# A change to a kernel

A Trainium2 kernel in raw Bass. Each change is traced through the code before it is run; then its result is given, and at the end why.

## The inputs

From the reference program:

~~~python
D_MODEL = 1024
BATCH = 1
SEQ = 512
DEPTH = 1
RET_HEADS = 4
RET_QK_DIM = 128
RET_V_DIM = 256
RET_CHUNK = 128
RET_QK_WIDTH = RET_HEADS * RET_QK_DIM
RET_V_WIDTH = RET_HEADS * RET_V_DIM
ROPE_BASE = 10000.0
SGU_GROUPS = 4
SGU_GROUP_DIM = 256
SGU_CHUNK = 128
SGU_WIDTH = SGU_GROUPS * SGU_GROUP_DIM
IN_WIDTHS = (RET_QK_WIDTH, RET_QK_WIDTH, RET_V_WIDTH, RET_V_WIDTH, SGU_WIDTH, SGU_WIDTH, D_MODEL, D_MODEL)
IN_WIDTH = 7168
IN_SPLITS = (512, 1024, 2048, 3072, 4096, 5120, 6144)
PEER_HEADS = 8
PEER_N_KEYS = 128
PEER_N_EXPERTS = PEER_N_KEYS * PEER_N_KEYS
PEER_KEY_DIM = 256
PEER_HALF = PEER_KEY_DIM // 2
PEER_TOPK = 16
PEER_TOKEN_BLOCK = 128
N_MOD = 6
EPS = 1e-6
_first_inputs = first_inputs
_narrow_inputs = first_inputs
DEPTH_2 = 2
CTX_LEN = 256
GRID_W = 64
BLOCK = 128
WINDOW = 128
NEG_INF = -1e30
H_A = 8
HKV_A = 2
G_A = H_A // HKV_A
HD_A = 64
SCALE_A = HD_A ** -0.5
H_B = 8
Q_LORA = 384
KV_LORA = 256
NOPE_B = 64
ROPE_B = 32
V_B = 64
W_C = 512
def setup_inputs(seed=0):
    out = dict(first_inputs(seed))
    for name, value in second_inputs(seed + 1).items():
        if name != "x":
            out[name + "_2"] = value
    return out
def setup_inputs(seed=0):
    import zlib
    import numpy as np
    out = dict(_drawn_inputs(seed))
    spreads = {}
    factors = {'c_2': 2.751,
     'ctx_2': 42.282,
     'c_ctx_2': 41.87,
     'b_mod_2': 8.0,
     'g_pre_2': 8.0,
     'g_post_2': 8.0,
     'sink_2': 8.0,
     'g_qa_2': 64.0,
     'w_qb_2': 37.139,
     'g_kva_2': 64.0,
     'w_kvb_2': 36.604,
     'conv_w_2': 2.753}
    for name, (base, spread) in spreads.items():
        noise = np.random.default_rng([zlib.crc32(name.encode()), seed]).standard_normal(out[name].shape)
        drawn = base * np.exp(spread * noise) if base else spread * noise
        out[name] = jnp.asarray(drawn.astype(out[name].dtype))
    for name, factor in factors.items():
        out[name] = (out[name] * factor).astype(out[name].dtype)
    return out
~~~

## The kernel

This version passes the check below. Parts that the changes do not touch are left out, as marked.

~~~python
import numpy as np
import concourse.bass as bass
from concourse import mybir
from contextlib import ExitStack
P = 128
D = 1024
T = 512
C = 256
A = T + C
KD = D // P
TX, TA = T // P, A // P
EPS = 1e-6
# ... lines 13 to 16 left out
LAYERS = 2
# ... lines 18 to 24 left out
RING = 8
QUAD, QUADS = 32, 4
SPREAD = (1, 2, 3, 0)
SLOTS = 4
# ... lines 29 to 35 left out
TB = 16
# ... lines 37 to 42 stand in the diff
AHEAD, STEP, WIDE = 11, 7, 7
# ... lines 44 to 74 left out
CONSTS = [("ident", 128), ("perm128", 128), ("permA", 128), ("iota128", 128)]
# ... lines 76 to 81 left out
        self.jobs, self.by_key, self.ranks = [], {}, {"A": 0, "V": 0}
        self.chunks, self.free, self.chunk_at = [], [], {}
        self.splits, self.split_at, self.split_of, self.limit, self.look = [], {}, {}, np.inf, LOOK
        self.summing, self.mods, self.in_bank = {}, [None] * MODS0, {}
    def chunk(self, key, what, split=True):
        n = len(self.chunks)
        self.chunk_at[key] = n
# ... lines 89 to 97 left out
    def job(self, key, owner, frees=(), bank=None):
        j = Job()
        j.key, j.owner, j.fill, j.rank = key, owner, len(self.jobs), self.ranks[owner]
        j.bank = j.fill % RING if bank is None else bank
        j.before = self.in_bank.get(j.bank)
# ... lines 103 to 106 left out
        assert key not in self.by_key
        self.by_key[key] = j
# ... lines 109 to 123 left out
def make_plan():
    p = Plan()
    def lin(key, what, owner, n, cols=("x",)):
        for f in range(n):
            p.chunk((key, f), (*what, f))
            for c in cols:
                p.job((key, f, c), owner, [(key, f)] if c == cols[-1] else [])
    def rows(key, what, owner, beside, means=False):
        for pair in range(4):
# ... lines 133 to 140 left out
    def spreads(key):
        for g in SPREAD:
            p.job((*key, "to", g), "V" if g in SPREAD[2:] else "A")
# ... lines 144 to 174 left out
    for name, at in (("g_ret", 2048), ("u", 3072)):
# ... lines 176 to 185 left out
    for gate, at, name in (("gate_a", 5120, "ret_out"), ("gate_b", 6144, "sgu_out")):
# ... lines 187 to 228 left out
    for l in range(LAYERS):
        upd = l < LAYERS - 1
# ... lines 231 to 238 left out
        p.job((("latkv", l), 0, "c"), "A")
# ... lines 240 to 247 stand in the diff
        p.job(("krb", l, "c"), "A")
        if l == 0:
            latents("lat", "qlb", 0)
# ... lines 251 to 256 stand in the diff
        p.limit += QL - 1 + l
# ... lines 258 to 382 left out
        for f in range(4):
            for name, owner in (("cc", "A"), ("uc", "V"), ("bc", "V"), ("zc", "A")):
# ... lines 385 to 390 stand in the diff
            for f in range(8):
                p.look = LOOK + (f >= 6)
                p.chunk((("wo", l), f), ("w_o", l, f))
# ... lines 394 to 396 left out
                if f == 1:
                    spreads(("post", l, "c"))
                if f == 3:
                    p.job(("pre", l + 1, "c"), "A")
# ... lines 401 to 410 stand in the diff
    return p
class Counts:
    def __init__(self, eng, plan):
        self.eng, self.plan = eng, plan
        self.made, self.taken, self.last = {}, {}, None
    def at(self, sem, value):
        assert value > 0
        return value
    def inc(self, sem):
        self.made[sem.name] = self.made.get(sem.name, 0) + 1
        self.last = sem
        return 1
    def own(self):
        return self.last, self.at(self.last, self.made[self.last.name])
    def next(self, sem, n=1):
        self.taken[sem.name] = self.taken.get(sem.name, 0) + n
        return self.at(sem, self.taken[sem.name])
    def filling(self, filled, key):
        return self.at(filled, self.plan.by_key[key].fill + 1)
    def reading(self, sem, key):
        return self.at(sem, self.plan.by_key[key].rank + 1)
    def loaded(self, w_loaded, n):
        return w_loaded[n % SLOTS], 16 * (n // SLOTS + 1)
    def emptied(self, filled, v_used, n):
        c = self.plan.splits[n - SLOTS]
        return (v_used, self.plan.summing[c]) if c in self.plan.summing else (filled, self.plan.free[c])
def build(nc, plan, d, out):
    f32, u32, i32 = mybir.dt.float32, mybir.dt.uint32, mybir.dt.int32
# ... lines 439 to 444 stand in the diff
    ctx = ExitStack()
    with ctx:
        def sb(name, shape, dt=f32):
            return ctx.enter_context(nc.sbuf_tensor(name, shape, dt))
        vec = sb("vec", [P, NVEC])
        consts = {n: sb(n, [P, w]) for n, w in CONSTS}
# ... lines 451 to 457 left out
        post = sb("post", [P, LAYERS, 2, KD])
        rt0 = -(-nc.sbuf_base // 32) * 32
        rt = sb("rt", [P, A])
        rk = sb("rk", [P, A])
        cond = nc.alloc_sbuf_tensor_at("cond", [P, D], f32, offset=rt0 + 4 * T)
        tab = sb("tab", [P, 4096])
# ... lines 464 to 471 left out
        def place(name, at, *dims, dt=f32):
            assert at + int(np.prod(dims)) <= POOL, name
            return nc.alloc_sbuf_tensor_at(name, [P, *dims], dt, offset=pool0 + 4 * at)
        WR = place("WR", 0, SLOTS, KD, P)
        WH, WL = place("WH", 4096, SLOTS, KD, P, dt=f32r), place("WL", 8192, SLOTS, KD, P, dt=f32r)
        X0 = 12288
        bank = [ctx.enter_context(nc.psum_tensor(f"bank{b}", [P, 512], f32)) for b in range(RING)]
        def sem(name):
            return ctx.enter_context(nc.semaphore(name))
        filled = sem("filled")
        act_read, dve_read = sem("act_read"), sem("dve_read")
        act_step, dve_step = sem("act_step"), sem("dve_step")
# ... lines 484 to 500 left out
        sgu_loaded, sub_loaded, out_done = sem("sgu_loaded"), sem("sub_loaded"), sem("out_done")
# ... lines 502 to 519 left out
        t_full, t_hi, t_split = sem("t_full"), sem("t_hi"), sem("t_split")
        x_kept, x_back = sem("x_kept"), sem("x_back")
        res_ready = sem("res_ready")
# ... lines 523 to 529 left out
        cr_ready, ch_high, ch_ready = sem("cr_ready"), sem("ch_high"), sem("ch_ready")
# ... lines 531 to 536 stand in the diff
        def col(t, tt):
            return t[:, tt * P:(tt + 1) * P]
# ... lines 539 to 589 left out
        H2 = {"x": (Hxh, Hxl), "c": (Hch, Hcl)}
        B0 = X0 + 12288
        X2 = place("X2", B0 + 14336, KD, A)
# ... lines 593 to 613 left out
        y2h, y2l = place("y2h", B0 + 3072, 4, A, dt=f32r), place("y2l", B0 + 6144, 4, A, dt=f32r)
        SG, SG2 = place("SG", B0 + 19200, 2, A), place("SG2", B0 + 6144, 2, A)
        C1, ZP = place("C1", B0 + 15360, 2, A), place("ZP", B0 + 16896, 2, A + 4)
# ... lines 617 to 622 stand in the diff
                for n_, t_ in (("A", SrowA), ("B", SrowB))}
# ... lines 624 to 632 left out
        def own_cols(c):
            return slice(0, T if c == "x" else C)
# ... lines 635 to 637 left out
        def _(sp):
# ... lines 639 to 704 left out
            for c in range(2, NK):
                load(v0 + c)
                if c == XT_FROM:
                    sp.wait_ge(filled, k.filling(filled, ("U", NK - 1)))
                    sp.wait_ge(xt_stored, 16)
                if 0 <= c - XT_FROM < 2 * KD and (c - XT_FROM) % 2 == 0:
                    j = (c - XT_FROM) // 2
                    sp.dma_start(X1[:, j, :], xt_dram[:, j, :]).then_inc(xt_back, 16)
# ... lines 713 to 715 left out
                if 2 <= t < NK // KPT and part < GATE_PARTS:
# ... lines 717 to 722 stand in the diff
            pool.wait_ge(sgu_loaded, 64)
            nc.gpsimd.affine_select(out=ws, in_=ws, pattern=[[0, 4], [1, P]], compare_op=ALU.is_ge,
                                           fill=0.0, base=0, channel_multiplier=-1).then_inc(ws_ready, k.inc(ws_ready))
# ... lines 726 to 758 left out
        def _(pe):
# ... lines 760 to 764 left out
            def halves(key):
                n = plan.split_at[key]
                pe.wait_ge(w_split, k.at(w_split, n + 1))
                return WH[:, n % SLOTS, :, :], WL[:, n % SLOTS, :, :]
            def three(a, b):
                return [(a[0], b[0]), (a[1], b[0]), (a[0], b[1])]
# ... lines 771 to 780 left out
                def calls(b):
                    for n, (a, r) in enumerate(pairs):
                        if tiles is not None and n % per == 0:
                            pe.wait_ge(tiles, k.next(tiles))
                        yield nc.tensor.matmul(b[0:rows, out_cols], a, r, start=n == 0, stop=n == len(pairs) - 1)
# ... lines 786 to 798 left out
            def linear(key, chunk, src, cols, rows=P, tiles=None):
                wh, wl = halves(chunk)
                pairs = []
                for j in range(KD):
                    pairs += three((wh[:, j, 0:rows], wl[:, j, 0:rows]), [h[:, j, cols] for h in src])
                product(key, slice(0, cols.stop - cols.start), pairs, rows, tiles, 3)
# ... lines 805 to 821 left out
            def two_chunks(parts, src, cols):
                banks = []
                for key, _ in parts:
                    before = plan.by_key[key].before
                    free = act_read if before.owner == "A" else dve_read
                    pe.wait_ge(free, k.reading(free, before.key))
                    banks.append(bank[plan.by_key[key].bank][:, 0:cols.stop - cols.start])
                for tiles in ((0, 1, 2), (3, 4, 5), (6, 7)):
                    for i, (_, chunk) in enumerate(parts):
                        wh, wl = halves(chunk)
                        for j in tiles:
                            if i == 0:
                                pe.wait_ge(t_split, k.next(t_split))
                            for n, (a, r) in enumerate(three((wh[:, j, :], wl[:, j, :]), [h[:, j, cols] for h in src])):
# ... lines 836 to 841 stand in the diff
            H1 = (Hh, Hl)
            def token_rows(key, means=None):
                for pair in range(4):
# ... lines 845 to 848 left out
                    s0 = plan.split_at[(key, 2 * pair)] % SLOTS
# ... lines 850 to 855 left out
            def sum_squares(key, src, n, w, ready=sq_ready):
                q = w // QUADS
                def calls(b):
# ... lines 859 to 865 left out
            def spread_norm(key, r_, w):
                pe.wait_ge(norm_ready, k.next(norm_ready))
                for g in SPREAD:
                    p0 = slice(QUAD * g, QUAD * (g + 1))
                    product((*key, "to", g), slice(0, w // QUADS), [(ones[p0, :], r_[p0, 0:w // QUADS])])
# ... lines 871 to 878 left out
                def calls(b):
                    for i in range(KD):
                        p0 = QUAD * (i % QUADS)
                        yield nc.tensor.matmul(b[p0:p0 + QUAD, 0:256], cvec[:, i, :], wvec[j][:, i, :],
                                               start=i < QUADS, stop=i >= KD - QUADS)
# ... lines 884 to 886 left out
                def calls(b):
                    for i in range(2):
                        yield nc.tensor.matmul(b[:, i:i + 1], mrow[:, j % 2, i * P:(i + 1) * P], V("fold"),
                                               start=True, stop=True)
# ... lines 891 to 912 left out
                    def calls(b, h=h, e=e):
                        for jt in range(TX):
                            yield nc.tensor.matmul(
                                b[:, jt * P:T], Vr[:, jt, h * RET_DV + e * P:h * RET_DV + (e + 1) * P],
                                ST[:, h % 2, jt, jt * P:T], start=jt == 0, stop=jt == TX - 1)
# ... lines 918 to 949 left out
                def calls(b, f=f):
                    for n in range(TX):
                        yield nc.tensor.matmul(col(b, n), SV[:, n, f * P:(f + 1) * P], ws[:, f // 2, :],
                                               start=True, stop=True)
# ... lines 954 to 976 left out
                        def calls(b, half=half):
                            for j in range(4):
                                yield nc.tensor.transpose(col(b, j), col(XW[:, 4 * half + j, :], SPARSE),
                                                          consts["ident"][:, :])
# ... lines 981 to 983 left out
                    def calls(b, f=f - 1):
                        for t in range(TX):
                            yield nc.tensor.matmul(col(b, t), col(Q2[:, f % 2, :], t), sub[:, f, :],
                                                   start=True, stop=True)
# ... lines 988 to 993 left out
                def calls(b):
                    for t in range(4):
                        yield nc.tensor.matmul(col(b, t), hotB[:, n % HOTS, t, :], hotA[:, n % HOTS, t, :],
                                               start=True, stop=True)
# ... lines 998 to 1000 left out
                def calls(b):
                    for n, src in enumerate((kk1, kk2, gg)):
                        yield nc.tensor.transpose(col(b, n), src.rearrange("p a b -> p (a b)"), consts["ident"][:, :])
# ... lines 1004 to 1027 left out
                nc.tensor.transpose(bank[sums[dd].bank][:, TN:T], acc[:, 0, dd * P:(dd + 1) * P], consts["ident"][:, :])\
                    .then_inc(filled, 1)
            def first_sums():
# ... lines 1031 to 1037 left out
                for n, j in enumerate(V_ORDER):
                    pe.wait_ge(sq_ready, k.next(sq_ready))
                    on = dict(start=n == 0, stop=n == KD - 1)
                    for g in range(QUADS):
                        last = nc.tensor.matmul(bp[QUAD * g:QUAD * (g + 1), 0:q], gw[:, j, :],
                                                X2W[:, j, g * q:(g + 1) * q], **on)
                    if n == KD - 1:
                        last.then_inc(filled, 1)
                    for g in range(QUADS):
                        last = nc.tensor.matmul(bf[QUAD * g:QUAD * (g + 1), 0:q], ones[:, 0:QUAD],
                                                X2W[:, j, g * q:(g + 1) * q], **on)
                    if n == KD - 1:
                        last.then_inc(filled, 1)
            for l in range(LAYERS):
                upd = l < LAYERS - 1
                xc = ("x", "c") if upd else ("x",)
                def latent(key, f, c):
                    linear(((key, l), f, c), ((key, l), f), H2[c], own_cols(c))
                def rotary_key(c):
# ... lines 1057 to 1066 stand in the diff
                if l == 0:
# ... lines 1068 to 1073 stand in the diff
                    for _ in values_c:
                        pass
                def queries_a():
                    for i in range(6):
# ... lines 1078 to 1082 left out
                        if i:
                            f = KEY_FIRST[i - 1]
                            pe.wait_ge(act_read, k.reading(act_read, ("qa", l, f, "x")))
# ... lines 1086 to 1092 left out
                        def calls(b, tiles=tiles, c=c):
                            for n, t in enumerate(tiles):
                                vt = col(vT[:, 0, :], t) if upd or c == "x" else col(vc, t - TX)
                                yield nc.tensor.transpose(col(b, n), vt, consts["ident"][:, :])
# ... lines 1097 to 1103 left out
                            def calls(b, t0=t0, t1=t1):
                                for t in range(t0, t1):
                                    yield nc.tensor.transpose(col(b, t - t0), col(Srow[kind][u % 4], t),
                                                              consts["ident"][:, :])
# ... lines 1108 to 1134 left out
                            pe.wait_ge(act_read, k.reading(act_read, ("T", "A", l, 2 * j + 1, 1 if len(tiles) > 4 else 0)
                                                           if j else ("vat", l, "c")))
                            def calls(b, j=j, tiles=tiles):
                                for n_, t in enumerate(tiles):
                                    for s in range(2):
                                        r_ = slice(HDA * s, HDA * (s + 1))
                                        yield nc.tensor.matmul(b[r_, 0:P], vA[:, t, r_], PTA[j % 2][:, s, n_, :],
                                                               start=n_ == 0, stop=n_ == len(tiles) - 1)
# ... lines 1143 to 1179 left out
                            pe.wait_ge(act_read, k.reading(act_read, ("T", "B", l, 2 * j + 1, 1 if len(tiles) > 4 else 0)))
# ... lines 1181 to 1196 left out
                            def calls(bk, c=c, f=f):
                                for n_, t in enumerate(range(0, TX) if c == "x" else range(TX, TA)):
                                    yield nc.tensor.transpose(col(bk, n_), col(spread_at(f), t),
                                                              consts["ident"][:, :])
# ... lines 1201 to 1247 left out
                for f in range(4):
# ... lines 1249 to 1254 stand in the diff
                    q = n_ // QUADS
                    def calls(b):
                        for n, (tile, ready) in enumerate(((OS[:, 0, xcols(c)], os_summed), (OS[:, KD - 1, xcols(c)], sq_ready))):
                            pe.wait_ge(ready, k.next(ready))
                            for g in range(QUADS):
                                yield nc.tensor.matmul(b[QUAD * g:QUAD * (g + 1), 0:q], ones[:, 0:QUAD],
                                                       tile[:, g * q:(g + 1) * q], start=n == 0, stop=n == 1)
                    fill(("post", l, c), calls)
                if upd:
                    two_chunks([((("woc", l), f, "c"), (("woc", l), f)) for f in range(2)], H2["c"], own_cols("c"))
# ... lines 1265 to 1275 stand in the diff
                        spread_norm(("post", l, "c"), rt[:, T:A], C)
                    if upd and f == 3:
# ... lines 1278 to 1290 stand in the diff
        def _(act):
            k = Counts(act, plan)
            dma = act.dma_start
            dma(vec[:, :], d["vec"][:, :]).then_inc(vec_loaded, 16)
            def high(n):
                c = plan.splits[n]
                act.wait_ge(*k.loaded(w_loaded, c))
                if n >= SLOTS:
                    act.wait_ge(*k.emptied(filled, v_used, n))
# ... lines 1300 to 1311 left out
            def filled_at(key):
                ahead(key)
                return k.filling(filled, key)
# ... lines 1315 to 1317 left out
            def out_of(key, dst, src_cols, func=ACT.Copy, rows=P, **kw):
                act.wait_ge(filled, filled_at(key))
                j = plan.by_key[key]
                assert j.owner == "A" and k.made.get(act_read.name, 0) == j.rank, key
                src = src_cols(bank[j.bank]) if callable(src_cols) else bank[j.bank][0:rows, src_cols]
                act.activation(dst, src, func, **kw).then_inc(act_read, k.inc(act_read))
# ... lines 1324 to 1327 left out
            def root(key, r_, w, n):
                out_of(key, r_[:, 0:w // QUADS], slice(0, w // QUADS), ACT.Sqrt,
                       scale=QUAD * QUAD / n, bias=epsq[:, 0:1])
            def spread_norm(key, r_, w):
                q = w // QUADS
                for g in SPREAD[:2]:
                    out_of((*key, "to", g), r_[:, g * q:(g + 1) * q], slice(0, q))
# ... lines 1335 to 1511 left out
            for c in range(NK):
# ... lines 1513 to 1520 left out
                if c == 24:
# ... lines 1522 to 1526 left out
                    dma(X2[:, 4:KD, T:A], d["ctx"][:, 4:KD, :]).then_inc(ctx_loaded, 16)
# ... lines 1528 to 1531 left out
            dma(tab[:, 0:4 * T + 3 * P], d["tab2"][:, :]).then_inc(tab2_loaded, 16)
            act.wait_ge(filled, k.filling(filled, ("V", KD - 1)))
            dma(X2[:, 0:4, T:A], d["ctx"][:, 0:4, :]).then_inc(rest_loaded, 16)
# ... lines 1535 to 1537 left out
            for l in range(LAYERS):
                upd = l < LAYERS - 1
                xc = ("x", "c") if upd else ("x",)
# ... lines 1541 to 1546 stand in the diff
                           scale=QUAD * QUAD / D, bias=epsx[:, 0:1])
                    root(("final",), rk, T, D)
                    latent("latkv", 1, "c")
                else:
                    for j in range(KD):
                        act.wait_ge(res_ready, k.next(res_ready))
                        square(X2, X2W, j, T)
                        if j == 1:
# ... lines 1555 to 1566 stand in the diff
                        out_of(("va", l, "c"), vc, slice(0, C))
# ... lines 1568 to 1576 left out
                def rows_out(kind, us, j):
                    if j >= 2:
                        act.wait_ge(filled, filled_at(("Y", kind, l, j - 2)))
                    for s in range(2):
                        u = 2 * j + s
                        tiles = us[u][3] - us[u][2] + 2
# ... lines 1583 to 1711 left out
                for f in range(5):
                    if f < 4:
# ... lines 1714 to 1717 left out
                        for c in xc:
                            out_of(("zc", l, f, c), C2[:, f % 2, xcols(c)], slice(0, T if c == "x" else C), ACT.Silu)
# ... lines 1720 to 1725 stand in the diff
                for f in range(8):
# ... lines 1727 to 1733 left out
                def projected(key, f, c, last):
                    n_ = T if c == "x" else C
                    act.wait_ge(filled, filled_at(key))
                    act.activation(OS[:, f, xcols(c)], bank[plan.by_key[key].bank][:, 0:n_], ACT.Square)\
                        .then_inc(sq_ready if last else os_ready, k.inc(sq_ready if last else os_ready))
                    out_of(key, OF[:, f, xcols(c)], slice(0, n_), ACT.Identity,
                           scale=post[:, l, 0 if c == "x" else 1, f:f + 1])
                if upd:
                    for f in range(8):
                        projected((("woc", l), f, "c"), f, "c", f == KD - 1)
                        if f == 0:
# ... lines 1745 to 1755 stand in the diff
                        spread_norm(("post", l, "c"), rt[:, T:A], C)
                    if upd and f == 2:
                        for j in BACK_ORDER:
                            act.wait_ge(resc_ready, k.next(resc_ready))
                            act.activation(X2W[:, j, T:A], X2[:, j, T:A], ACT.Square).then_inc(sq_ready, k.inc(sq_ready))
                    if upd and f == 3:
                        root(("pre", l + 1, "c"), rt[:, T:A], C, D)
                    if upd and f == 4:
                        spread_norm(("pre", l + 1, "c"), rt[:, T:A], C)
# ... lines 1765 to 1778 stand in the diff
            v = nc.vector
            v1 = v.scalar_tensor_tensor
            def low(n):
                dve.wait_ge(w_hi, k.at(w_hi, n + 1))
                if n >= SLOTS:
                    dve.wait_ge(*k.emptied(filled, v_used, n))
# ... lines 1785 to 1826 left out
            def bank_of(key):
                ahead(key)
                dve.wait_ge(filled, k.filling(filled, key))
                j = plan.by_key[key]
                assert j.owner == "V" and k.made.get(dve_read.name, 0) == j.rank, key
                return bank[j.bank]
# ... lines 1833 to 1850 left out
            def inverted(key, r_, w):
                dve.wait_ge(act_read, act_at(key))
                v.reciprocal(r_[:, 0:w // QUADS], r_[:, 0:w // QUADS]).then_inc(norm_ready, k.inc(norm_ready))
            def spread_norm(key, r_, w):
                q = w // QUADS
                for g in SPREAD[2:]:
                    v.tensor_copy(r_[:, g * q:(g + 1) * q], bank_of((*key, "to", g))[:, 0:q])\
                        .then_inc(dve_read, k.inc(dve_read))
                dve.wait_ge(*k.own())
                dve.wait_ge(act_read, act_at((*key, "to", SPREAD[1])))
# ... lines 1861 to 2286 left out
            for l in range(LAYERS):
# ... lines 2288 to 2332 left out
                            v.tensor_tensor_reduce(Srow["A"][u % 4][:, at:at + n_], b[:, 0:n_], add, -HDA ** -0.5, bound,
                                                   ALU.add, ALU.min,
                                                   least[:, qb, h:h + 1] if part else firsts[:, u % 8:u % 8 + 1])\
# ... lines 2336 to 2431 left out
                def branch(b):
# ... lines 2433 to 2435 left out
                    for f in range(4):
                        dve.wait_ge(act_read, act_at((("z", b, l), f, xc[-1])))
# ... lines 2438 to 2440 left out
                        for c in xc:
                            n_ = T if c == "x" else C
                            v.tensor_tensor(yT[:, f, xcols(c)], bank_of(("yt", b, l, f, c))[:, 0:n_],
                                            yT[:, f, xcols(c)], ALU.mult).then_inc(dve_read, k.inc(dve_read))
# ... lines 2445 to 2450 stand in the diff
                v.tensor_tensor(QH[NOPE:QKB, 0, 0:T], b[QKB:P, :], sinB[QKB:P, :], ALU.mult)\
# ... lines 2452 to 2460 left out
                inverted(("qn", l), rt, w)
                spread_norm(("qn", l), rt, w)
# ... lines 2463 to 2469 stand in the diff
                attend_a()
                branch(0)
                for f in range(4):
# ... lines 2473 to 2477 left out
                    for c, z0, n_ in spans:
                        dve.wait_ge(act_read, act_at(("cc", l, f, c)))
# ... lines 2480 to 2518 left out
                def residual(f, c, done):
                    v.tensor_tensor(OF[:, f, xcols(c)], OF[:, f, xcols(c)], rt[:, xcols(c)], ALU.mult)\
                        .then_inc(dve_step, k.inc(dve_step))
                    dve.wait_ge(*k.own())
                    v.tensor_tensor(X2[:, f, xcols(c)], X2[:, f, xcols(c)], OF[:, f, xcols(c)], ALU.add)\
                        .then_inc(done, k.inc(done))
                added = {}
                if upd:
# ... lines 2527 to 2533 stand in the diff
                    if upd and f == 1:
                        spread_norm(("post", l, "c"), rt[:, T:A], C)
                        dve.wait_ge(x_back, k.at(x_back, 16 * (l + 1)))
                    if upd and f in (1, 2):
                        for j in BACK_ORDER[4 * (f - 1):4 * f]:
                            if j == 0:
                                dve.wait_ge(first_back, 16)
# ... lines 2541 to 2546 left out
                            scaled_c(l + 1, j)
# ... lines 2548 to 2561 stand in the diff
def lay_chunk(what, a):
    kind, rest = what[0], what[1:]
# ... lines 2564 to 2568 left out
    if kind in ("w_in", "w_ret_out", "w_sgu_out", "w_out", "peer_w_q"):
        at = rest[0] + rest[1] * P
        return tiles_of(a[kind][0][:, at:at + P])
    if kind == "in2":
        at = rest[1] + (rest[2] * P if len(rest) > 2 else 0)
# ... lines 2574 to 2613 left out
def swap(n, half, at=0):
# ... lines 2615 to 2622 left out
    consts = np.concatenate([np.eye(P, dtype=f), swap(P, 64), swap(P, 32),
                             np.tile(np.arange(P, dtype=f), (P, 1))], axis=1)
# ... lines 2625 to 2647 left out
def kernel(**inputs):
# ... lines 2649 to 2651 left out
    plan = make_plan()
# ... lines 2653 to 2665 left out
    consts, tab1, tab2 = shape_constants()
# ... lines 2667 to 2679 left out
    nc = bacc.Bacc("TRN2", target_bir_lowering=False, num_devices=1)
# ... lines 2681 to 2688 stand in the diff
~~~

## The check

Each version is built for the chip and then run in the instruction-level simulator with its race detector on. The run must end, and the outputs must be finite and agree with the reference within bounds. A version can fail by a data race, a semaphore race, a deadlock, NaN or inf, wrong values, a read of memory that it has not written, or a refusal by the build. The simulator fills memory that was never written with NaN and refuses most reads of bytes that still belong to an earlier tile.

## Change 1, to the kernel above

~~~diff
--- before.py
+++ after.py
@@ -37,6 +37,7 @@
 NTB = TN // TB
 KPT, GES = 8, 8
 GATE_PARTS = 6
+LATE_ROWS = ((0, 1), (2, 3, 4), (5, 6, 7))
 TSPLIT = 24
 ROWS = 4
 PICKS = PH * PK
@@ -240,8 +241,12 @@
         if l == 0:
             p.job(("pre", l, "x"), "A")
             p.job(("final",), "A")
+        for j in LATE_ROWS[0] if l else ():
+            p.job(("xrow", j), "A")
         latents("latkv", "kvlb", 1)
         p.job((("latkv", l), 1, "c"), "A")
+        for j in LATE_ROWS[1] if l else ():
+            p.job(("xrow", j), "A")
         if l == 0:
             spreads(("pre", l, "x"))
         p.chunk(("krb", l), ("krb", l))
@@ -251,6 +256,8 @@
             p.job((("lat", l), 0, "c"), "A")
         else:
             p.job(("pre", l, "x"), "A")
+            for j in LATE_ROWS[2]:
+                p.job(("xrow", j), "A")
             spreads(("pre", l, "x"))
             p.chunk(("vac", l), ("in2", l, IN_AT["va"]))
             p.job(("va", l, "c"), "A", [("vac", l)])
@@ -385,6 +392,9 @@
                 p.chunk((name, l, f), ("in2", l, IN_AT[name], f))
                 for c in xc:
                     p.job((name, l, f, c), owner, [(name, l, f)] if c == xc[-1] else [])
+        if not upd:
+            for half in range(2):
+                p.job(("postrow", half), "A")
         merge(2)
         if upd:
             lin(("woc", l), ("w_o", l), "A", 8, ("c",))
@@ -401,10 +411,14 @@
                 if f == 4:
                     spreads(("pre", l + 1, "c"))
             p.look = LOOK
+            p.job(("post", l, "x"), "A")
+            spreads(("post", l, "x"))
         else:
-            lin(("wo", l), ("w_o", l), "A", 8)
-        p.job(("post", l, "x"), "A")
-        spreads(("post", l, "x"))
+            for pair in range(4):
+                for s in range(2):
+                    p.chunk((("wo", l), 2 * pair + s), ("w_o", l, 2 * pair + s))
+                for t in range(TX):
+                    p.job((("wo", l), pair, t), "V", [(("wo", l), 2 * pair + s) for s in range(2)] if t == TX - 1 else [])
     assert len(p.mods) == MODS
     p.mod_of = {c: n for n, c in enumerate(p.mods) if n >= MODS0}
     p.row_of = {n: i for i, n in enumerate(n for n, what in enumerate(p.chunks) if what[0] != "V")}
@@ -439,6 +453,7 @@
     ALU, ACT, AX = mybir.AluOpType, mybir.ActivationFunctionType, mybir.AxisListType.X
     f32r = mybir.dt.float32r
     x_dram = nc.dram_tensor("x_kept", [P, KD, A], f32, kind="Internal").ap()
+    rows_dram = nc.dram_tensor("rows_kept", [P, TX, D], f32, kind="Internal").ap()
     gates_dram = nc.dram_tensor("gates_by_expert", [NK // KPT, P, NTB, KPT * TB], f32, kind="Internal").ap()
     ge_dram = nc.dram_tensor("gelu_by_expert", [NK, P, TN], f32, kind="Internal").ap()
     xt_dram = nc.dram_tensor("x_between", [P, KD, T], f32, kind="Internal").ap()
@@ -531,6 +546,8 @@
         resc_ready, gated_c, first_back = sem("resc_ready"), sem("gated_c"), sem("first_back")
         sink_in, sink_ready = sem("sink_in"), sem("sink_ready")
         os_ready, os_summed = sem("os_ready"), sem("os_summed")
+        part_squared, mean_ready, root_ready = sem("part_squared"), sem("mean_ready"), sem("root_ready")
+        out_ready = sem("out_ready")
         block = ctx.enter_context(nc.Block())
         def V(name, k=0, n=1):
             return vec[:, VEC[name] + k:VEC[name] + k + n]
@@ -617,6 +634,12 @@
         C2 = tab[:, 2560:4096].rearrange("p (a b) -> p a b", a=2)
         OF = place("OF", B0, KD, A)
         OS = place("OS", B0 + 6144, KD, A)
+        XR = place("XR", B0 + 10240, TX, D)
+        OR, squared = place("OR", B0, TX, D), place("squared", B0 + 4096, 4, TX, 256)
+        sumq, mean3 = place("sumq", B0 + 8192, 4, TX), place("mean3", B0 + 8208, TX)
+        rootq = place("rootq", B0 + 8216, TX)
+        XB = place("XB", B0 + 15360, TX, D)
+        post_row = tab[:, 0:D]
         cosA, sinA, cosB, sinB = (tab[:, k * T:(k + 1) * T] for k in range(4))
         band = tab[:, 4 * T:4 * T + 3 * P]
         Srow = {n_: [t_[:, r, :] for r in range(3)] + [tab[:, 2560:2560 + A]]
@@ -717,6 +740,15 @@
                     load_gates(t, part * NTB // GATE_PARTS, (part + 1) * NTB // GATE_PARTS)
             for n in range(v0 + NK, len(plan.chunks)):
                 load(n)
+                if n == plan.chunk_at[("vac", 1)] + SLOTS:
+                    sp.wait_ge(act_read, k.reading(act_read, ("xrow", KD - 1)))
+                    sp.dma_start(rows_dram[:, :, :], XR[:, :, :]).then_inc(x_kept, 16)
+            for t in range(TX):
+                for half in range(2):
+                    sp.wait_ge(out_ready, 2 * t + half + 1)
+                    cols = slice(half * D // 2, (half + 1) * D // 2)
+                    sp.dma_start(out[:, t, cols], XB[:, t, cols]).then_inc(out_done, 16)
+            sp.wait_ge(out_done, 16 * 2 * TX)
         @block.gpsimd
         def _(pool):
             k = Counts(pool, plan)
@@ -836,6 +868,28 @@
                                 last = nc.tensor.matmul(banks[i], a, r, start=j == 0 and n == 0, stop=j == KD - 1 and n == 2)
                         if tiles[-1] == KD - 1:
                             last.then_inc(filled, 1)
+            def out_rows(l):
+                for pair in range(4):
+                    for s in range(2):
+                        halves((("wo", l), 2 * pair + s))
+                    s0 = plan.split_at[(("wo", l), 2 * pair)] % SLOTS
+                    assert s0 % 2 == 0
+                    groups = ((0, 1, 2), (3, 4, 5), (6, 7)) if pair == 0 else (range(KD),)
+                    for tiles in groups:
+                        for t in range(TX):
+                            job = plan.by_key[(("wo", l), pair, t)]
+                            if tiles[0] == 0:
+                                free = act_read if job.before.owner == "A" else dve_read
+                                pe.wait_ge(free, k.reading(free, job.before.key))
+                            b = bank[job.bank][:, 0:256]
+                            for j in tiles:
+                                if pair == 0 and t == 0:
+                                    pe.wait_ge(t_split, k.next(t_split))
+                                for n, (a, r) in enumerate(three([col(h[:, j, :], t) for h in H2["x"]],
+                                                                 [w[:, s0:s0 + 2, j, :] for w in (WH, WL)])):
+                                    last = nc.tensor.matmul(b, a, r, start=j == 0 and n == 0, stop=j == KD - 1 and n == 2)
+                            if tiles[-1] == KD - 1:
+                                last.then_inc(filled, 1)
             def together(parts, src):
                 for _ in by_tile(parts, src):
                     pass
@@ -1057,10 +1111,21 @@
                     linear(("krb", l, c), ("krb", l), H2[c], own_cols(c), P if c == "x" else QKB)
                 if l == 0:
                     pe.wait_ge(ch_ready, k.next(ch_ready, KD))
+                def rows_kept(tiles):
+                    for j in tiles:
+                        pe.wait_ge(res_ready, k.at(res_ready, KD + j + 1))
+                        def calls(b, j=j):
+                            for t in range(TX):
+                                yield nc.tensor.transpose(col(b, t), col(X2[:, j, 0:T], t), consts["ident"][:, :])
+                        fill(("xrow", j), calls)
                 latent("latkv", 0, "c")
                 if l == 0:
                     first_sums()
+                else:
+                    rows_kept(LATE_ROWS[0])
                 latent("latkv", 1, "c")
+                if l:
+                    rows_kept(LATE_ROWS[1])
                 if l == 0:
                     spread_norm(("pre", l, "x"), rt, T)
                 rotary_key("c")
@@ -1068,6 +1133,7 @@
                     latent("lat", 0, "c")
                 else:
                     sum_squares(("pre", l, "x"), lambda j: X2W[:, j, 0:T], KD, T)
+                    rows_kept(LATE_ROWS[2])
                     values_c = in_halves(("va", l, "c"), ("vac", l), H2["c"], own_cols("c"))
                     next(values_c)
                     spread_norm(("pre", l, "x"), rt, T)
@@ -1249,6 +1315,14 @@
                     for name in ("cc", "uc", "bc", "zc"):
                         for c in xc:
                             linear((name, l, f, c), (name, l, f), H2[c], own_cols(c))
+                if not upd:
+                    for half in range(2):
+                        def calls(b, half=half):
+                            for n in range(4):
+                                j = 4 * half + n
+                                yield nc.tensor.transpose(col(b, n), post[:, l, 0, j:j + 1].to_broadcast([P, P]),
+                                                          consts["ident"][:, :])
+                        fill(("postrow", half), calls)
                 merge(2)
                 def post_sums(c):
                     n_ = T if c == "x" else C
@@ -1265,11 +1339,10 @@
                     for f in range(2, 8):
                         linear((("woc", l), f, "c"), (("woc", l), f), H2["c"], own_cols("c"))
                 else:
-                    two_chunks([((("wo", l), f, "x"), (("wo", l), f)) for f in range(2)], H2["x"], own_cols("x"))
-                for f in range(8):
-                    if upd or f > 1:
-                        linear((("wo", l), f, "x"), (("wo", l), f), H2["x"], own_cols("x"),
-                               tiles=t_split if f == 0 else None)
+                    out_rows(l)
+                for f in range(8) if upd else ():
+                    linear((("wo", l), f, "x"), (("wo", l), f), H2["x"], own_cols("x"),
+                           tiles=t_split if f == 0 else None)
                     if upd and f == 0:
                         post_sums("c")
                     if upd and f == 1:
@@ -1278,13 +1351,12 @@
                         sum_squares(("pre", l + 1, "c"), lambda j: X2W[:, BACK_ORDER[j], T:A], KD, C)
                     if upd and f == 4:
                         spread_norm(("pre", l + 1, "c"), rt[:, T:A], C)
-                post_sums("x")
                 if upd:
+                    post_sums("x")
                     pe.wait_ge(ch_ready, k.next(ch_ready, KD))
                     keys_c = in_halves(("qa", l + 1, 4, "c"), ("kac", l + 1), H2["c"], own_cols("c"))
                     next(keys_c)
-                spread_norm(("post", l, "x"), rt, T)
-                if upd:
+                    spread_norm(("post", l, "x"), rt, T)
                     for _ in keys_c:
                         pass
         @block.scalar
@@ -1541,6 +1613,9 @@
                 w = A if upd else T
                 def latent(key, f, c):
                     out_of(((key, l), f, c), LAT[:, f + (QL if key == "latkv" else 0), xcols(c)], own_cols(c))
+                def rows_kept(tiles):
+                    for j in tiles:
+                        out_of(("xrow", j), XR[:, :, j * P:(j + 1) * P], lambda b: b[:, :].rearrange("p (t n) -> p t n", t=TX))
                 if l == 0:
                     latent("latkv", 0, "c")
                     out_of(("pre", l, "x"), rt[:, 0:T // QUADS], slice(0, T // QUADS), ACT.Sqrt,
@@ -1555,12 +1630,16 @@
                             out_of(("qa", l, 4, "c"), kc, slice(0, C))
                         if j == 3:
                             latent("latkv", 0, "c")
+                        if j == 4:
+                            rows_kept(LATE_ROWS[0])
                         if j == 5:
                             latent("latkv", 1, "c")
+                        if j == 6:
+                            rows_kept(LATE_ROWS[1])
                         if j == 7:
                             out_of(("krb", l, "c"), KR[0:QKB, 0, T:A], slice(0, C), rows=QKB)
-                    dma(x_dram[:, :, :], X2[:, :, :]).then_inc(x_kept, 16)
                     root(("pre", l, "x"), rt, T, D)
+                    rows_kept(LATE_ROWS[2])
                 spread_norm(("pre", l, "x"), rt, T)
                 for j in range(KD):
                     if l and j == 2:
@@ -1720,6 +1799,9 @@
                     if f:
                         act.wait_ge(c_ready, k.at(c_ready, 4 * l + f))
                         high_tile(y2h[:, f - 1, 0:w], yT[:, f - 1, 0:w])
+                if not upd:
+                    for half in range(2):
+                        out_of(("postrow", half), post_row[:, half * 512:(half + 1) * 512], slice(0, 512))
                 merge(2)
                 sqrt_table(3 + l)
                 act.wait_ge(filled, filled_at(("gate", 2, l, 7, xc[-1])))
@@ -1745,11 +1827,25 @@
                             dma(X2[:, 2:KD, :], x_dram[:, 2:KD, :]).then_inc(x_back, 16)
                         act.wait_ge(gated, k.next(gated))
                         high_tile(Hxh[:, f, :], M4[:, f, 0:T])
-                for f in range(8):
+                for pair in range(4) if not upd else ():
+                    for t in range(TX):
+                        key = (("wo", l), pair, t)
+                        act.wait_ge(filled, filled_at(key))
+                        act.activation(squared[:, pair, t, :], bank[plan.by_key[key].bank][:, 0:256], ACT.Square,
+                                       accum_out=sumq[:, pair, t:t + 1]).then_inc(part_squared, k.inc(part_squared))
+                        if pair == t == 0:
+                            dma(XB[:, :, :], rows_dram[:, :, :]).then_inc(x_back, 16)
+                        if pair == 3:
+                            last_sum = k.own()
+                            if t == 0:
+                                act.wait_ge(mean_ready, 1)
+                            act.wait_ge(*last_sum)
+                            act.activation(rootq[:, t:t + 1], sumq[:, pair, t:t + 1], ACT.Sqrt, scale=1.0 / D,
+                                           bias=mean3[:, t:t + 1]).then_inc(root_ready, k.inc(root_ready))
+                for f in range(8) if upd else ():
                     projected((("wo", l), f, "x"), f, "x", f == KD - 1)
                     if f == 0:
-                        first = 0 if not upd else 2
-                        dma(X2[:, 0:first or KD, :], x_dram[:, 0:first or KD, :]).then_inc(first_back if upd else x_back, 16)
+                        dma(X2[:, 0:2, :], x_dram[:, 0:2, :]).then_inc(first_back, 16)
                     if upd and f == 0:
                         root(("post", l, "c"), rt[:, T:A], C, D)
                     if upd and f == 1:
@@ -1765,14 +1861,10 @@
                     if upd and f in (5, 6):
                         for j in range(4 * (f - 5), 4 * (f - 4)):
                             shift_c(l + 1, j)
-                root(("post", l, "x"), rt, T, D)
                 if upd:
+                    root(("post", l, "x"), rt, T, D)
                     through(("krb", l + 1))
-                spread_norm(("post", l, "x"), rt, T)
-            for f in range(0, KD, 2):
-                act.wait_ge(res_ready, k.next(res_ready, 2))
-                dma(out[:, f:f + 2, :], X2[:, f:f + 2, 0:T]).then_inc(out_done, 16)
-            act.wait_ge(out_done, 16 * KD // 2)
+                    spread_norm(("post", l, "x"), rt, T)
         @block.vector
         def _(dve):
             k = Counts(dve, plan)
@@ -2445,6 +2537,8 @@
                     for f in range(4):
                         low_tile(y2l[:, f, 0:w], yT[:, f, 0:w], y2h[:, f, 0:w])
                     merge(b)
+                if l:
+                    dve.wait_ge(x_kept, k.at(x_kept, 16 * (l + 1)))
                 b = bank_of(("krb", l, "x"))
                 v.tensor_tensor(KR[NOPE:QKB, 0, 0:T], b[NOPE:QKB, :], cosB[NOPE:QKB, :], ALU.mult)\
                     .then_inc(dve_step, k.inc(dve_step))
@@ -2463,7 +2557,8 @@
                 for j in range(QL):
                     v1(LAT[:, j, 0:w], LAT[:, j, 0:w], V(f"qa{l}", j), rt[:, 0:w], ALU.mult, ALU.mult)\
                         .then_inc(lat_ready, k.inc(lat_ready))
-                dve.wait_ge(x_kept, k.at(x_kept, 16 * (l + 1)))
+                if l == 0:
+                    dve.wait_ge(x_kept, k.at(x_kept, 16))
                 attend_b()
                 branch(1)
                 queries_a()
@@ -2527,7 +2622,33 @@
                     for f in range(8):
                         squares_added((("woc", l), f, "c"), f, "c")
                         sum_low("x", f)
-                for f in range(8):
+                for pair in range(4) if not upd else ():
+                    for t in range(TX):
+                        b = bank_of((("wo", l), pair, t))
+                        dve.wait_ge(part_squared, k.next(part_squared))
+                        cols = slice(pair * 256, (pair + 1) * 256)
+                        v.tensor_tensor(OR[:, t, cols], b[:, 0:256], post_row[:, cols], ALU.mult)\
+                            .then_inc(dve_read, k.inc(dve_read))
+                        if pair == 3:
+                            scaled_row = k.own()
+                            dve.wait_ge(root_ready, k.next(root_ready))
+                            v.reciprocal(rootq[:, t:t + 1], rootq[:, t:t + 1]).then_inc(dve_step, k.inc(dve_step))
+                            dve.wait_ge(*k.own())
+                            dve.wait_ge(*scaled_row)
+                            if t == 0:
+                                dve.wait_ge(x_back, k.at(x_back, 16 * (l + 1)))
+                            for half in range(2):
+                                cols = slice(half * D // 2, (half + 1) * D // 2)
+                                v1(XB[:, t, cols], OR[:, t, cols], rootq[:, t:t + 1], XB[:, t, cols], ALU.mult, ALU.add)\
+                                    .then_inc(out_ready, k.inc(out_ready))
+                    if pair in (1, 2):
+                        a, b = (sumq[:, 0, :], sumq[:, 1, :]) if pair == 1 else (mean3[:, :], sumq[:, 2, :])
+                        v.tensor_tensor(mean3[:, :], a, b, ALU.add).then_inc(dve_step, k.inc(dve_step))
+                        dve.wait_ge(*k.own())
+                    if pair == 2:
+                        v.tensor_scalar(mean3[:, :], mean3[:, :], 1.0 / D, EPS, ALU.mult, ALU.add)\
+                            .then_inc(mean_ready, k.inc(mean_ready))
+                for f in range(8) if upd else ():
                     squares_added((("wo", l), f, "x"), f, "x")
                     if upd and f == 0:
                         inverted(("post", l, "c"), rt[:, T:A], C)
@@ -2548,14 +2669,14 @@
                     if upd and f in (5, 6):
                         for j in range(4 * (f - 5), 4 * (f - 4)):
                             lowered_c(l + 1, j)
-                inverted(("post", l, "x"), rt, T)
                 if upd:
+                    inverted(("post", l, "x"), rt, T)
                     through(("krb", l + 1))
-                spread_norm(("post", l, "x"), rt, T)
-                dve.wait_ge(x_back, k.at(x_back, 16 * (l + 1)))
-                for f in range(8):
-                    residual(f, "x", res_ready)
-                dve.wait_ge(*k.own())
+                    spread_norm(("post", l, "x"), rt, T)
+                    dve.wait_ge(x_back, k.at(x_back, 16 * (l + 1)))
+                    for f in range(8):
+                        residual(f, "x", res_ready)
+                    dve.wait_ge(*k.own())
 def tiles_of(w):
     k, n = w.shape
     return w.reshape(k // P, P, n).transpose(1, 0, 2).reshape(P, k // P * n)
@@ -2681,8 +2802,8 @@
     f32 = mybir.dt.float32
     arrays = {n: np.ascontiguousarray(v) for n, v in arrays.items()}
     d = {n: nc.dram_tensor(f"in_{n}", v.shape, f32, kind="ExternalInput").ap() for n, v in arrays.items()}
-    out = nc.dram_tensor("out_features", (P, KD, T), f32, kind="ExternalOutput").ap()
+    out = nc.dram_tensor("out_features", (P, TX, D), f32, kind="ExternalOutput").ap()
     build(nc, plan, d, out)
     got = run_bass_kernel_spmd(nc, [{f"in_{n}": v for n, v in arrays.items()}], core_ids=[0])
     y = got.results[0]["out_features"]
-    return np.ascontiguousarray(y.transpose(2, 1, 0).reshape(1, T, D))
+    return np.ascontiguousarray(y.transpose(1, 0, 2).reshape(1, T, D))
~~~

### Trace

1. Diff in order.
- Plan: `LATE_ROWS`; layer 1 gains eight `xrow` A jobs, two `postrow` A jobs, and sixteen V jobs `(("wo",1),pair,t)` for the eight old `wo` jobs. The `post x` job and spreads become layer 0 only.
- DRAM: `rows_dram` added; `out` becomes `(P,TX,D)`.
- Semaphores: `part_squared`, `mean_ready`, `root_ready`, `out_ready`.
- SBUF: `XR`, `OR`, `squared`, `sumq`, `mean3`, `rootq`, `XB`, `post_row`.
- SP: store of `XR`, eight output stores, final wait.
- PE: `out_rows`, `rows_kept`, `postrow` transposes.
- ACT: `rows_kept`, `postrow`, squares and roots; old `x_dram` store and output DMAs removed for layer 1.
- DVE: `x_kept` wait moved for layer 1; row epilogue.
- Host: transpose changed.

2. Do fills agree with the plan at the start of layer 1? Plan: latkv 0 c, xrow 0-1, latkv 1 c, xrow 2-4, krb c, pre x, xrow 5-7, spreads, va c. PE: `latent("latkv", 0, "c")`, rows 0, latent 1, rows 1, `rotary_key("c")`, `sum_squares`, rows 2, then `next(values_c)`. The orders are equal. ACT: latkv 0 at j=3, xrow 0-1 at j=4, latkv 1 at j=5, xrow 2-4 at j=6, krb at j=7, root, xrow 5-7. Ranks agree, so the assertion in `out_of` holds. Eight added jobs leave `fill % RING` unchanged for the jobs after the last of them, up to `postrow`.

3. Can PE's `res_ready` wait be met? It asks for KD+j+1: 9 for j=0, 13 for j=4, 16 for j=7. Layer 0's `residual(f,"x",res_ready)` gives eight increments. Reaching 16 needs eight earlier ones, from the stage that first builds X2. Those lines are left out. The old output wait took further values through `k.next`, which does not reveal the base. Without the earlier eight this is a hang; the printed code does not settle it. If the base is eight, each value is exactly tile j of layer 0's result, incremented on one engine.

4. Is the transposed residual placed correctly? `xrow` j puts token tile t in bank columns tP to (t+1)P, and ACT copies `b.rearrange("p (t n) -> p t n")` to `XR[:, :, j*P:(j+1)*P]`. Both are [128,4,128]; `XR[p,t,jP+n]` is X2[n,j,tP+p]. All operands are f32, written to PSUM by PE and read by ACT, so they are legal.

5. Does XR hit live data? XR spans B0+10240 to B0+14336, ending exactly where X2 starts. OS ends at B0+12288, but its layer 0 readers precede layer 1: the `post x` sums feed the norm that every residual needs, and each piece of XR is written after its own tile's residual. X2W, LAT and KR have hidden addresses. ACT writes squares, latents and KR context columns between XR pieces, so an overlap there would matter. No printed placement shows one. The DVE wait is now before the first `KR`/`QH` write, which protects later reuse of XR by that engine.

6. Can that moved wait deadlock? SP stores XR after `load(vac+4)`, which presumably needs chunk vac split. PE needs vac's halves at `next(values_c)`, before the pre x spreads, so ACT and DVE must split vac before DVE reaches krb x. SP then waits for xrow 7, whose ACT read precedes those spreads. `x_kept` reaches 32 with no dependence on krb x. The layer 1 increment follows xrow, long after DVE's layer 0 wait for 16, so each wait has one meaning.

7. `post_row` is tab[0:1024], over cosA and sinA. DVE's `queries_a()`, `attend_a()` and `branch(0)` precede the convolution. ACT at f=4 waits `c_ready` at 4l+4 = 8, so these DVE uses are finished. Other uses of tab are left out. The transpose of `post[:, l, 0, j:j+1]` broadcast along the free dimension gives out[m,k]=post[k], a row repeated on all partitions. Four 128-column outputs fill one bank, and none accumulates. `slice(0,512)` copies the whole bank.

8. `out_rows`, pair 0: both chunks are awaited, and four banks are opened at tiles 0-2. Each first takes its predecessor's read wait. Tiles 3-5 and 6-7 continue them. The matmul start flag is only j=0,n=0, so each bank has one clear; the groups lie in different banks. The stationary operand is token tile [128,128], the moving one is [128,2,128], and output has 256 columns. `t_split` is taken only at t=0, eight times. Fills finish t=0,1,2,3. In pair 1 each t completes by itself; in pair 3 likewise. Weight slots are freed by t=3, after every use. The parity of `s0` is asserted, and the full split count is hidden; this change adds no chunk.

9. Are two readers on one bank ordered? ACT squares the bank and increments `part_squared`; DVE waits 1 through 16 in turn, then reads and increments `dve_read`. PE reuses the bank after `dve_read`, which includes ACT's completion. This keeps ACT and DVE apart in the bank, as the Trainium skill's PSUM page requires even of two reads.

10. Statistics: after pair 1, DVE adds sumq 0 and 1; after pair 2 it adds sumq 2 and then forms total/D+EPS. Own waits stand between these dependent operations. ACT pair 3 waits `mean_ready` 1 and its own last square, then computes sqrt(sumq3/D+mean3). That is the root of mean square plus EPS. DVE waits `root_ready` 1..4, then inverts and waits for itself. `scaled_row` captures the OR write before the reciprocal changes `k.last`. The formula bank·post/root + residual matches the old one.

11. Epilogue memory: OR is B0 to +4096, squared +4096 to +8192, sumq to +8208, mean3 to +8212, rootq +8216 to +8220. They are disjoint and inside the old OF/OS span. PE read y2h and y2l in `merge(2)`, before wo fills. XB is +15360 to +19456, over C1, ZP and the first 256 columns of SG at +19200. The DMA starts after the first wo fill, which required all eight `t_split`; gating is finished. The old code reloaded X2 over this same span, but the ordering here rests on `t_split`.

12. `x_back` gets 16 in layer 0 and 16 here; DVE waits for 32 before reading XB. The rows_dram store precedes this load through DVE's `x_kept` wait. SP waits `out_ready` 1..8 in DVE's exact t,half order and finally 128 on `out_done`; eight DMAs supply it. Host `transpose(1,0,2)` restores token tP+p.

13. Removed work: `post x` root, inversion, spreads and sums disappear from plan, PE, ACT and DVE together for layer 1. The final DVE wait is dropped for layer 1, and ACT's output waits are replaced by SP's waits.

14. No printed fault remains. The riskiest access is XR beside hidden X2W, LAT and KR, with the `res_ready` base next; a failure would most likely be a race or hang. The moved `dve.wait_ge(x_kept, k.at(x_kept, 16 * (l + 1)))` closes its DVE reuse. The forecast leans towards a pass.

Verdict before the run: it passes the check (chance of passing: 68 in 100).

### Result

The version passed the check. It also gave the right result on a Trainium2 chip.

## Why change 1 passed

A near version failed with a data race:

~~~text
PsumBankConflict: PSUM bank conflict (core 0): Activation READ(bank0) and the earlier DVE READ(bank0) both use PSUM bank 0, partitions 0-31, and nothing orders them: the earlier instruction is DVE instruction #3475 and engine Activation is only synchronized with DVE instructions through #3468.
Prior Instruction I-37148 : DVE TensorTensor wait:S[filled]>=1505 out=[dt.float32@OR_162_set+768:[[4096, 128], [1, 256]]] in=[dt.float32@bank0_set:[[512, 128], [1, 256]], dt.float32@tab_set+768:[[4096, 128], [1, 256]]] op=AluOpType.mult  update:S[dve_read]++1
[cut]
~~~

From that version to this one:

~~~diff
--- before.py
+++ after.py
@@ -2626,6 +2626,5 @@
                     for t in range(TX):
                         b = bank_of((("wo", l), pair, t))
-                        if pair < 3:
-                            dve.wait_ge(part_squared, k.next(part_squared))
+                        dve.wait_ge(part_squared, k.next(part_squared))
                         cols = slice(pair * 256, (pair + 1) * 256)
                         v.tensor_tensor(OR[:, t, cols], b[:, 0:256], post_row[:, cols], ALU.mult)\
~~~

The easiest place to break is one PSUM bank with two readers. For each `(("wo", l), pair, t)`, ACT squares `bank[...][:, 0:256]` and DVE multiplies the same 256 columns by `post_row`. Both start from `filled`, which orders them only after PE. The line that separates them is `dve.wait_ge(part_squared, k.next(part_squared))`. ACT increments `part_squared` on the square itself, once per tile, so the n-th DVE read follows the n-th ACT read, for 16 tiles.

The near version kept that wait only for `pair < 3`. Its message names the DVE TensorTensor writing `OR` at +768 from bank0 with `tab` at +768. Since 768 = 3 * 256, that is pair 3, t = 0, and it waits only on `filled` >= 1505. The other access is an Activation READ of bank0, likely the square of the same tile. `root_ready` comes after the multiply, so it cannot order it.

The rule is in the Trainium skill's PSUM page: two engines must not access one bank and quadrant at once, reads against reads included. The message applies it. PE refills a bank after `dve_read`, which with the wait also implies that ACT has finished. The full version passed in the simulator and gave the right result on the chip.

The trace in hindsight. The forecast was right. Step 9 decided it: it found both readers and the `part_squared` wait, counted 1 through 16, and cited the read-against-read rule. Step 14 then ranked `XR` and the `res_ready` base as riskier, while the near version broke at step 9's place. Steps 3, 5 and 6 left doubts on unprinted lines: the eight earlier `res_ready` increments, the addresses of X2W, LAT and KR, and the split of `vac`. The passing run settles that the `res_ready` waits are met, that the `vac` chain does not hang and that no race with `XR` was found, though it does not print the addresses.

To carry over. When a change makes ACT and DVE both read one matmul result from a PSUM bank, check that every tile, the last group included, has a wait between the two reads, since a shared wait on the fill orders neither against the other.
